# Two transformer blocks with attention, convolution, expert routing and gated recurrence

A Trainium2 kernel in Tile, and a series of changes to it. Each change is traced through the code, then its result is given.

The kernel runs 256 tokens of width 1024 through two blocks; the first joins attention and a convolution branch, then routes tokens to 32 experts. Most large products split each fp32 operand into a high and a low part and add three TensorE matmuls in PSUM, while VectorE and ScalarE evacuate and combine. Python generators interleave independent chains: `weave` advances a main stream of projections and steps a side stream such as `attention`. Weights, wide activations and half-width temporaries come from pools whose tags share slots (`raw`, `wk`, `hf`), and long-lived vectors sit in a constant pool. Dependencies are tracked per instruction in code order, so a read is ordered behind the writes that the code places before it.

## The inputs

The reference program's inputs, by name, type and shape:

~~~text
x: float32 [1, 256, 1024]
c: float32 [1, 1024]
w_ada: float32 [1, 1024, 6144]
b_ada: float32 [1, 6144]
g_norm1: float32 [1, 1024]
g_norm2: float32 [1, 1024]
w_in: float32 [1, 1024, 5120]
g_q: float32 [1, 64]
g_k: float32 [1, 64]
conv_w: float32 [1, 3, 512]
conv_b: float32 [1, 512]
w_pa: float32 [1, 512, 1024]
w_pb: float32 [1, 512, 1024]
w_o: float32 [1, 1024, 1024]
w_rg: float32 [1, 1024, 4]
b_rg: float32 [1, 4]
w_re: float32 [1, 1024, 32]
b_re: float32 [1, 32]
w1: float32 [1, 32, 1024, 512]
w3: float32 [1, 32, 1024, 512]
w2: float32 [1, 32, 512, 1024]
p_2: float32 [1, 1, 256, 256]
norm_mix_g_2: float32 [1, 1024]
w_in_2: float32 [1, 1024, 5640]
hg_lb_logits_2: float32 [2, 512]
hg_onorm_g_2: float32 [1, 128]
fox_f_bias_2: float32 [1, 8]
fox_q_norm_g_2: float32 [1, 64]
fox_k_norm_g_2: float32 [1, 64]
w_branch_a_2: float32 [1, 512, 1024]
w_branch_b_2: float32 [1, 512, 1024]
w_out_2: float32 [1, 1024, 1024]
norm_ffn_g_2: float32 [1, 1024]
w_ffn_gate_2: float32 [1, 1024, 2816]
w_ffn_up_2: float32 [1, 1024, 2816]
w_ffn_down_2: float32 [1, 2816, 1024]
norm_ple_g_2: float32 [1, 1024]
w_ple_gate_2: float32 [1, 1024, 1024]
w_ple_proj_2: float32 [1, 256, 1024]
~~~

## The kernel

This version passes the check below. Parts that the changes do not touch are left out, as marked.

~~~python
from contextlib import ExitStack
import numpy as np
import concourse.bass as bass
import concourse.tile as tile
from concourse import mybir
F32 = mybir.dt.float32
F32R = mybir.dt.float32r
BF16 = mybir.dt.bfloat16
I32 = mybir.dt.int32
AF = mybir.ActivationFunctionType
OP = mybir.AluOpType
AX = mybir.AxisListType
PSUM = bass.MemoryType.PSUM
P = 128
T = 256
D = 1024
NE = 32
CAP = 64
EPS = 1e-6
NEG = -1.0e30
D_FF = 2816
RAW, SPL = 7, 4
RING_KINDS = ["w"] * 4 + ["r"] * RAW + ["s"] * SPL + ["w"] * 2
PLE_AT = 1, 1
RING = len(RING_KINDS)
LN_EXP = "natural_log_exp_and_others"
TABLES = {AF.Ln: LN_EXP, AF.Exp: LN_EXP, AF.Abs: LN_EXP, AF.Sigmoid: "sigmoid_and_others",
          AF.Silu: "silu_and_others"}
INPUTS = [
    "x", "c", "w_ada", "b_ada", "g_norm1", "g_norm2", "w_in", "g_q", "g_k", "conv_w", "conv_b",
    "w_pa", "w_pb", "w_o", "w_rg", "b_rg", "w_re", "b_re", "w1", "w3", "w2", "p_2",
    "norm_mix_g_2", "w_in_2", "hg_lb_logits_2", "hg_onorm_g_2", "fox_f_bias_2",
    "fox_q_norm_g_2", "fox_k_norm_g_2", "w_branch_a_2", "w_branch_b_2", "w_out_2",
    "norm_ffn_g_2", "w_ffn_gate_2", "w_ffn_up_2", "w_ffn_down_2", "norm_ple_g_2",
    "w_ple_gate_2", "w_ple_proj_2",
]
def shape_constants():
    parts, at = [], {}
    def put(name, a):
        a = np.asarray(a, np.float32).reshape(P, -1)
        at[name] = (sum(q.shape[1] for q in parts), a.shape[1])
        parts.append(a)
    i = np.arange(P)
    put("ident", np.eye(P))
    put("every32", (i % 32 == 0).astype(np.float32))
    put("causal", np.where(i[None, :] <= i[:, None], 0.0, NEG))
    put("before", (i[:, None] < i[None, :]).astype(np.float32))
    pos = np.arange(T, dtype=np.float32)
    inv = (np.float32(500000.0) ** (-np.arange(0, 16, 2, dtype=np.float32) / np.float32(16)))
    ang = (pos[:, None] * inv[None, :].astype(np.float32)).astype(np.float32)
    cos, sin = np.cos(ang).reshape(2, P, 8), np.sin(ang).reshape(2, P, 8)
    put("cos", np.stack([cos, cos], 2).transpose(1, 0, 2, 3))
    put("sin", sin.transpose(1, 0, 2))
    put("iota", np.broadcast_to(np.arange(P), (P, P)))
    put("down4", np.broadcast_to(4.0 - np.arange(4), (P, 4)))
    put("down8", np.broadcast_to(8.0 - np.arange(8), (P, 8)))
    lv = []
    s, t = np.arange(32)[:, None], np.arange(32)[None, :]
    for m in (16, 8, 4, 2, 1):
        lv.append((s // (2 * m) == t // (2 * m)) & (s % (2 * m) < m) & (t % (2 * m) >= m))
    lv.append(s == t)
    lv = np.stack(lv, 0).astype(np.float32).transpose(1, 0, 2)
    put("levels", np.tile(lv, (4, 1, 1)))
# ... lines 64 to 68 left out
CONSTS, CONST_AT = shape_constants()
FIRST = sum(CONST_AT["every32"])
class Kernel:
    def __init__(self, ctx, tc, A, out, dbg=None, stop=None):
        self.tc, self.nc, self.A, self.out = tc, tc.nc, A, out
        self.scratch = tc.nc.dram_tensor("scratch", (NE, P, 4), F32, kind="Internal").ap()
        self.dbg = dbg or {}
        self.stop = stop
        pool = lambda name, bufs, **k: ctx.enter_context(tc.tile_pool(name=name, bufs=bufs, **k))
# ... lines 78 to 89 left out
    def raw(self):
        return self.raw_p.tile([P, 2048], F32, tag="raw", name="raw")
    def work(self, name="w", dt=F32):
        return self.wk.tile([P, 1024], dt, tag="wk", name=name)
    def spare(self, name):
        return self.wk.tile([P, 1024], F32, tag="xs", name=name, bufs=2)
    def half(self, name, dt=F32, n=512):
        return self.hf.tile([P, n], dt, tag="hf", name=name)
    def mm(self, dt=F32):
        return self.ps_mm.tile([P, 512], dt, tag="mm", name="mm")
    def pa(self):
        return self.ps_a.tile([P, 512], F32, tag="pa", name="pa")
    def at(self):
        return self.ps_b.tile([P, 512], F32, tag="pb", name="pb")
    def act(self, out, in_, func, **kw):
        nc, tc = self.nc, self.tc
        kept = mybir.DependencyInfo(mybir.DependencyClass.NoSync, mybir.DependencyReason.DATA)
        if TABLES[func] != self.tables:
            self.tables = TABLES[func]
            load = nc.scalar.preload_act_table_set(self.tables)
            if self.last_act is not None:
                tc.add_manual_dep(load.ins, self.last_act, kept, reason="order of activation tables")
            self.last_act = load.ins.name
        i = nc.scalar.activation(out=out, in_=in_, func=func, **kw)
        if self.last_act is not None:
            tc.add_manual_dep(i.ins, self.last_act, kept, reason="order of activation tables")
        self.last_act = i.ins.name
    def small(self, shape, name, bufs=None, dt=F32):
        return self.sm.tile(shape, dt, tag=name, name=name, **({"bufs": bufs} if bufs else {}))
    def c(self, name):
        o, n = CONST_AT[name]
        return self.cst[:, o:o + n]
    def dump(self, name, ap, dst=None):
        if name in self.dbg:
            self.nc.sync.dma_start(dst(self.dbg[name]) if dst else self.dbg[name], ap)
    def load_cols(self, W, c0, nk, ncol):
        return self.load_rows(W, 0, nk, c0, ncol)
# ... lines 127 to 137 left out
    def split_w(self, v):
        nc = self.nc
        a, b = v.shape[1], v.shape[2]
        hi = self.spl_p.tile([P, a, b], F32R, tag="hi", name="hi")
        lo = self.spl_p.tile([P, a, b], F32R, tag="lo", name="lo")
        nc.scalar.activation(out=hi, in_=v, func=AF.Copy)
        nc.vector.tensor_tensor(out=lo, in0=v, in1=hi.bitcast(F32), op=OP.subtract)
        return hi, lo
    def split_x(self, src, hi, lo):
        nc = self.nc
        nc.scalar.activation(out=hi, in_=src, func=AF.Copy)
        nc.vector.tensor_tensor(out=lo, in0=src, in1=hi.bitcast(F32), op=OP.subtract)
    def mm3(self, out, l, r, first, last, skip=False):
        nc = self.nc
        (lh, ll), (rh, rl) = l, r
        kw = {"skip_group_check": True} if skip else {}
        nc.tensor.matmul(out, lh, rh, start=first, stop=False, **kw)
        nc.tensor.matmul(out, lh, rl, start=False, stop=False, **kw)
        nc.tensor.matmul(out, ll, rh, start=False, stop=last, **kw)
    def stat(self, W, cols, xT, nk, consume):
        wide = 2048 // nk
        for c0 in range(cols[0], cols[1], wide):
            v = self.load_cols(W, c0, nk, min(wide, cols[1] - c0))
            for o in range(0, v.shape[2], 256):
                j = (c0 + o - cols[0]) // 256
                yield from self.stat_unit(v[:, :, o:o + 256], xT, nk, lambda ps: consume(j, ps))
    def stat_unit(self, v, xT, nk, consume):
        sub = 1024 // nk
        ps = self.mm()
        parts = {}
        for h in range(2):
            c = h * 128 // sub
            if c not in parts:
                parts[c] = self.split_w(v[:, :, c * sub:(c + 1) * sub])
            hi, lo = parts[c]
            o = (h * 128) % sub
            for k in range(nk):
                self.mm3(ps[:, h * 256:(h + 1) * 256], (hi[:, k, o:o + 128], lo[:, k, o:o + 128]), xT(k),
                         k == 0, k == nk - 1)
            if h == 1:
                consume(ps)
            yield
    def moving(self, W, c0, xT, nk, consume, split=()):
        split = list(split)
        ps = [self.mm(), self.mm()]
        for k0 in range(0, nk, 4):
            v = None if split else self.load_rows(W, k0, 4, c0, 512)
            last = k0 + 4 == nk
            parts = [self.split_w(v[:, s:s + 2, :]) for s in (0, 2)] if last else None
            order = [(t, s) for t in range(2) for s in (0, 2)] if last else [(t, s) for s in (0, 2) for t in range(2)]
            for i, (t, s) in enumerate(order):
                if not last and t == 0:
                    hi, lo = split.pop(0) if v is None else self.split_w(v[:, s:s + 2, :])
                elif last:
                    hi, lo = parts[s // 2]
# ... lines 193 to 199 left out
                if i % 2:
                    yield
    @staticmethod
    def weave(main, side, pace=1.0):
        due = 0.0
        for _ in main:
            due += pace
            while due >= 1.0:
                next(side, None)
                due -= 1.0
        for _ in side:
            pass
    @staticmethod
    def run_all(*gens):
        for g in gens:
            for _ in g:
                pass
# ... lines 217 to 229 left out
    def square_sum(self, ss, t, h, x=None):
        sq = self.half("sq")
        self.nc.scalar.activation(out=sq, in_=(x or self.xres)[t][:, h * 512:(h + 1) * 512], func=AF.Square,
                                  accum_out=ss[:, t, h:h + 1])
    def row_rstd(self, ss):
        s = self.small([P, 2], "rss2")
        self.nc.vector.tensor_tensor(out=s, in0=ss[:, :, 0], in1=ss[:, :, 1], op=OP.add)
        return self.rstd(s, D, [P, 2])
    def sums(self):
        return self.small([P, 2, 2], "rss")
    def operands(self, name="hT"):
        hi = [self.work(name + "h", F32R) for _ in range(2)]
        lo = [self.work(name + "l", F32R) for _ in range(2)]
        def xT(k):
            s = slice((k % 4) * 256, (k % 4) * 256 + 256)
            return hi[k // 4][:, s], lo[k // 4][:, s]
        return xT
# ... lines 247 to 262 left out
    def rstd_rows(self, r, name):
        nc = self.nc
        ps = self.at()
        for t in range(2):
            nc.tensor.matmul(ps[:, t * P:(t + 1) * P], r[:, t:t + 1].to_broadcast([P, P]), self.c("ident"),
                             start=True, stop=True)
        R = self.half(name)[:, 0:T]
        nc.scalar.activation(out=R, in_=ps[:, 0:T], func=AF.Copy)
        return R.unsqueeze(1).to_broadcast([P, 2, T])
    def first_norm(self):
# ... lines 273 to 284 left out
        for q0 in (0, 2):
            turned = []
            for q in (q0, q0 + 1):
# ... lines 288 to 293 left out
                turned.append(ps.rearrange("p (k t) -> p k t", k=2))
            yield
            for q, p3 in enumerate(turned):
                d = self.xnT[q0 // 2][:, 2 * q:2 * q + 2, :]
                if q == 0:
                    nc.vector.tensor_copy(d, p3)
                else:
                    nc.scalar.activation(out=d, in_=p3, func=AF.Copy)
            yield
    def modulate(self, ks, scale, shift, xT):
        nc = self.nc
# ... lines 305 to 312 left out
    def rows_of(self, name, groups, queue):
        n = sum(g[2] for g in groups)
        vec = self.const.tile([n, P], F32, name=name)
        o = 0
        for label, a, m in groups:
            a = a[0] if len(a.shape) == 3 else a
            queue.dma_start(vec[o:o + m], a.rearrange("a (k p) -> (a k) p", p=P))
            self.vat[label] = name, o, m
            o += m
        return vec
    def to_cols(self, name, vec):
        n = vec.shape[0]
        ps = self.at()
        self.nc.tensor.transpose(ps[:, :n], vec, self.c("ident")[:n, :n])
        self.cols[name] = self.const.tile([P, n], F32, name=name + "c")
        self.nc.vector.tensor_copy(self.cols[name], ps[:, :n])
    def consts(self):
        nc, A = self.nc, self.A
        self.vat, self.cols = {}, {}
        self.cin = self.const.tile([P, 8], F32, name="cin")
        nc.scalar.dma_start(self.cin, A["c"].rearrange("a (p k) -> (a p) k", k=8))
        self.cst = self.const.tile([P, CONSTS.shape[1]], F32, name="cst")
        nc.scalar.dma_start(self.cst[:, 0:FIRST], A["consts"][:, 0:FIRST])
        self.vec1 = self.rows_of("vec1", [("b1", A["b_ada"][:, 0:2048], 16), ("g_norm1", A["g_norm1"], 8)], nc.scalar)
        self.xres = [self.const.tile([P, D], F32, name=f"xres{t}") for t in range(2)]
# ... lines 338 to 340 left out
        sc = self.const.tile([P, 8], F32, name="silu_c")
        self.act(out=sc, in_=self.cin, func=AF.Silu)
        self.cb = self.const.tile([P, 8, 32], F32, name="cb")
        nc.vector.tensor_copy(self.cb, sc.unsqueeze(2).to_broadcast([P, 8, 32]))
    def consts_next(self):
        nc, A = self.nc, self.A
        self.wrt = self.const.tile([P, 8, 64], F32, name="wrt")
        nc.vector.memset(self.wrt, 0.0)
        nc.sync.dma_start(self.cst[:, FIRST:], A["consts"][:, FIRST:])
        self.gqk = self.const.tile([P, 2, 64], F32, name="gqk")
        self.gfx = self.const.tile([P, 2, 64], F32, name="gfx")
        self.gon = self.const.tile([P, 128], F32, name="gon")
        self.brt = self.const.tile([P, 36], F32, name="brt")
        self.fbias = self.const.tile([8, 1], F32, name="fbias")
        def spread(dst, name, n):
            nc.sync.dma_start(dst, A[name].to_broadcast([P, n]))
# ... lines 357 to 370 left out
    def consts_late(self):
        nc = self.nc
        tile_ = lambda name: self.const.tile([P, P], BF16, name=name)
# ... lines 374 to 382 left out
    def col(self, name):
        tile_, o, n = self.vat[name]
        return self.cols[tile_][:, o:o + n]
    def ada_load(self, j):
        w = self.A["w_ada"][0].rearrange("(p k) c -> p k c", k=8)
        out = []
        for half in range(2):
            v = self.raw().rearrange("p (k c) -> p k c", k=4)
            self.nc.sync.dma_start(v, w[:, 4 * half:4 * half + 4, 512 * j:512 * j + 512])
            out.append(v)
        return out
    def ada_product(self, v):
        nc = self.nc
        ps = self.pa()
        for half in range(2):
            for g in range(4):
                nc.tensor.matmul(ps[32 * g:32 * g + 32], self.cb[:, 4 * half + g, :], v[half][:, g, :],
                                 start=half == 0, stop=half == 1, tile_position=(0, 32 * g))
            yield
        row = self.half("adarow")
        nc.vector.tensor_copy(row, ps)
        self.ada_row = row
    def ada_cols(self, j, row, cols):
        nc = self.nc
        ps = self.at()
        for m in range(4):
            nc.tensor.matmul(ps[:, m:m + 1], row[:, m * P:(m + 1) * P], self.c("every32"), start=True, stop=True)
        o = 4 * (j % 6)
        nc.vector.tensor_tensor(out=cols[:, 4 * (j % 2):4 * (j % 2) + 4], in0=ps[:, 0:4],
                                in1=self.col("b1" if j < 4 else "b2")[:, o:o + 4], op=OP.add)
    def ada(self, j, cols=None, rows=None):
        nc = self.nc
        if rows is not None:
            b = self.half("brow")
            nc.gpsimd.dma_start(b, self.A["b_ada"][:, 512 * j:512 * j + 512].to_broadcast([P, 512]))
        self.run_all(self.ada_product(self.ada_load(j)))
        if cols is not None:
            self.ada_cols(j, self.ada_row, cols)
        else:
            ps = self.at()
            nc.tensor.matmul(ps, self.c("every32").to_broadcast([P, P]), self.ada_row, start=True, stop=True)
            nc.vector.tensor_tensor(out=rows[:, 512 * (j % 2):512 * (j % 2) + 512], in0=ps, in1=b, op=OP.add)
    def head_norm(self, ps, gain, dst, rms=None):
        nc = self.nc
        sq = self.half("hsq")
        nc.scalar.activation(out=sq, in_=ps, func=AF.Square, **({} if rms is None else {"scale": rms}))
        ss = self.small([P, 8], "hss")
        nc.vector.tensor_reduce(out=ss, in_=sq.rearrange("p (h d) -> p h d", h=8), axis=AX.X, op=OP.add)
# ... lines 431 to 450 left out
    def att_prep(self, qk, crow=None):
# ... lines 452 to 457 left out
        if crow is None:
            kT = self.work("kT").rearrange("p (h t) -> p h t", h=4)
            key = lambda h: kT[:, h // 2, :]
        else:
            kz = [self.work("kz").rearrange("p (h t) -> p h t", h=4) for _ in range(2)]
            for i, z in enumerate(kz):
# ... lines 464 to 471 left out
        def put(dst, p4, s, z):
            nc.vector.tensor_copy(dst[0:64, 0:4:2, s], p4[0:64, 2 * z:2 * z + 2])
            nc.scalar.activation(out=dst[64:128, 1:4:2, s], in_=p4[64:128, 2 * z:2 * z + 2], func=AF.Copy)
        for t in range(2):
            s = slice(t * P, (t + 1) * P)
            for half in range(2):
# ... lines 478 to 485 left out
                elif crow is None:
                    nc.vector.tensor_copy(kT[:, :, s], p4)
                else:
                    for z in range(2):
                        put(kz[z], p4, s, z)
                yield
    def attention(self, qk, vt, crow=None, ccol=None):
        nc = self.nc
        ident = self.c("ident")
        yield from self.att_prep(qk, crow)
        qz, key = self.att_q, self.att_key
        mx, nb, sm, rs = (self.small([P, 2, 8], n, 2) for n in ("a_mx", "a_nb", "a_sm", "a_rs"))
        units = [(0, range(0, 4)), (0, range(4, 8))] + [(1, range(2 * i, 2 * i + 2)) for i in range(4)]
        def scores(i):
            t, hs = units[i]
            L = P * (t + 1)
# ... lines 502 to 509 left out
        def softmax(i, pv):
            t, hs = units[i]
            n = len(hs)
            L = P * (t + 1)
            hsl = slice(hs[0], hs[0] + n)
            nc.vector.tensor_reduce(out=mx[:, t, hsl], in_=pv, axis=AX.X, op=OP.max)
            if ccol is None:
                nc.vector.tensor_scalar(out=nb[:, t, hsl], in0=mx[:, t, hsl], scalar1=-0.125, scalar2=None,
                                        op0=OP.mult)
                scale = 0.125
            else:
                cc = ccol[:, t, hsl]
                nc.vector.tensor_tensor(out=mx[:, t, hsl], in0=mx[:, t, hsl], in1=cc, op=OP.add)
# ... lines 523 to 533 left out
        def turn(pr):
            ps = self.at()
            pt = self.half("a_pt")
            for b in range(4):
                nc.tensor.transpose(ps[:, b * P:(b + 1) * P], pr[:, b * P:(b + 1) * P], ident)
            nc.scalar.activation(out=pt, in_=ps, func=AF.Copy)
            return pt
        def values(i, pt):
            t, hs = units[i]
            n = len(hs)
            ps = self.at()
            o = ps[:, 0:n * 64].rearrange("p (j t) -> p j t", j=n // 2)
            for i, h in enumerate(hs):
                e = 64 * (h % 2)
                for k in range(t + 1):
                    c = i * P * (t + 1) + k * P
                    nc.tensor.matmul(o[e:e + 64, i // 2, :], vt[:, k, 64 * h:64 * h + 64], pt[:, c:c + P],
                                     start=k == 0, stop=k == t)
            s = slice(t * P, (t + 1) * P)
            j = hs[0] // 2
            self.split_x(o, self.att_hi[:, j:j + n // 2, s], self.att_lo[:, j:j + n // 2, s])
        sc = scores(0)
        yield
        for i in range(6):
            nx = scores(i + 1) if i < 5 else None
            pr = softmax(i, sc)
            yield
            pt = turn(pr)
            yield
            values(i, pt)
            yield
            sc = nx
    def att_new(self):
        hi = self.work("ath", F32R).rearrange("p (k t) -> p k t", k=4)
        lo = self.work("atl", F32R).rearrange("p (k t) -> p k t", k=4)
        self.att_hi, self.att_lo = hi, lo
        return lambda k: (hi[:, k, :], lo[:, k, :])
    def merge(self, gate, Wa, ya, Wb, yb):
        nc = self.nc
        mh = [self.work("mh", F32R) for _ in range(2)]
        ml = [self.work("ml", F32R) for _ in range(2)]
        wa = wb = None
        for j in range(4):
            sig = [gate(br, j) for br in range(2)]
            if j % 2 == 0:
                wa = self.load_cols(Wa, j * 256, 4, 512)
                wb = self.load_cols(Wb, j * 256, 4, 512)
            o = (j % 2) * 256
            for w, y, s in ((wb, yb, sig[1]), (wa, ya, sig[0])):
                def cons(ps):
                    nc.vector.tensor_tensor(out=s, in0=ps, in1=s, op=OP.mult)
                self.run_all(self.stat_unit(w[:, :, o:o + 256], y, 4, cons))
            nc.vector.tensor_tensor(out=sig[0], in0=sig[0], in1=sig[1], op=OP.add)
            d = slice((j % 2) * 512, (j % 2) * 512 + 512)
            self.split_x(sig[0], mh[j // 2][:, d], ml[j // 2][:, d])
        def xT(k):
            s = slice((k % 4) * 256, (k % 4) * 256 + 256)
            return mh[k // 4][:, s], ml[k // 4][:, s]
        return xT
    def start(self, w_in, sc1, sh1, hT, proj):
        nc = self.nc
        w = {2: self.ada_load(2), 0: self.ada_load(0)}
        v = [self.load_rows(w_in, 0, 4, 512 * i, 512) for i in range(2)]
        for j in (3, 1):
            w[j] = self.ada_load(j)
        for i in range(2):
            self.load_rows(w_in, 4, 4, 512 * i, 512, ahead=True)
        def scale(h, row):
            k = slice(4 * h, 4 * h + 4)
            self.ada_cols(2 + h, row, sc1)
            nc.vector.scalar_tensor_tensor(out=sc1[:, k], in0=sc1[:, k], scalar=1.0, in1=self.col("g_norm1")[:, k],
                                           op0=OP.add, op1=OP.mult)
        self.to_cols("vec1", self.vec1)
        norm = self.first_norm()
        self.run_all(self.ada_product(w[2]))
        scale(0, self.ada_row)
        a = self.ada_product(w[0])
        next(a)
        next(norm)
        next(norm)
        self.run_all(a)
        q = proj(0, [self.split_w(v[0][:, s:s + 2]) for s in (0, 2)])
        self.ada_cols(0, self.ada_row, sh1)
        next(norm)
        self.modulate((0, 1), sc1, sh1, hT)
        next(q)
        self.modulate((2, 3), sc1, sh1, hT)
        next(q)
        next(norm)
        k = proj(1, [self.split_w(v[1][:, s:s + 2]) for s in (0, 2)])
        a, b = self.ada_product(w[3]), self.ada_product(w[1])
        self.run_all(a)
        row = self.ada_row
        self.run_all(b)
        scale(1, row)
        self.ada_cols(1, self.ada_row, sh1)
        self.modulate((4, 5, 6, 7), sc1, sh1, hT)
        for _ in range(2):
            next(k)
        return q, k
    def block1(self):
        nc, A = self.nc, self.A
        w_in = A["w_in"][0]
        col = lambda n: self.const.tile([P, 8], F32, name=n)
# ... lines 638 to 647 left out
        self.consts_late()
        self.run_all(*proj)
        self.run_all(self.moving(w_in, 1024, hT, 8,
                                 lambda t, ps: nc.scalar.activation(out=vt[:, t], in_=ps, func=AF.Copy)))
        for t in range(2):
            self.rope(t, qk[t])
            self.dump("qk1", qk[t], lambda d: d[t])
        ya = self.att_new()
        ybh = self.work("ybh", F32R)
        ybl = self.work("ybl", F32R)
        cv = {}
        def conv(j, ps):
            i, m = divmod(j, 2)
            if i == 0:
                cv["x", m] = self.half("cx")
                nc.scalar.activation(out=cv["x", m], in_=ps, func=AF.Copy)
            elif i == 1:
                u = self.half("cu", n=516).rearrange("p (j t) -> p j t", j=2)
                nc.vector.memset(u[:, :, 0:2], 0.0)
                nc.vector.tensor_tensor(out=u[:, :, 2:258], in0=ps.rearrange("p (j t) -> p j t", j=2),
                                        in1=cv["x", m].rearrange("p (j t) -> p j t", j=2), op=OP.mult)
                y = self.half("cy")
                for jj in range(2):
                    k = 2 * m + jj
                    s = slice(jj * 256, jj * 256 + 256)
                    w = [self.col("conv_w")[:, 4 * q + k:4 * q + k + 1] for q in range(3)]
                    nc.vector.tensor_scalar(out=y[:, s], in0=u[:, jj, 0:256], scalar1=w[0], scalar2=None, op0=OP.mult)
                    for q in (1, 2):
                        nc.vector.scalar_tensor_tensor(out=y[:, s], in0=u[:, jj, q:q + 256], scalar=w[q],
                                                       in1=y[:, s], op0=OP.mult, op1=OP.add)
                cv["y", m] = y
            else:
                y = cv["y", m]
                for jj in range(2):
                    k = 2 * m + jj
                    s = slice(jj * 256, jj * 256 + 256)
                    nc.vector.scalar_tensor_tensor(out=y[:, s], in0=y[:, s],
                                                   scalar=self.col("conv_b")[:, k:k + 1], in1=ps[:, s],
                                                   op0=OP.add, op1=OP.mult)
                d = slice(m * 512, m * 512 + 512)
                self.split_x(y, ybh[:, d], ybl[:, d])
        yb = lambda k: (ybh[:, k * 256:(k + 1) * 256], ybl[:, k * 256:(k + 1) * 256])
        row = {n: self.work(n) for n in ("ga1", "ga2")}
        self.ga2 = row["ga2"]
        conv_at = [(0, 0), (1, 2), (2, 1)]
        ada = [(4, dict(rows=row["ga1"])), (5, dict(rows=row["ga1"])), (6, dict(cols=self.sh2c)),
               (7, dict(cols=self.sh2c)), (8, dict(cols=self.sc2c)), (9, dict(cols=self.sc2c)),
               (10, dict(rows=row["ga2"])), (11, dict(rows=row["ga2"]))]
        def main():
            n = 0
            for i, b in conv_at:
                for j in range(2):
                    c0 = 1536 + 512 * b + 256 * j
                    yield from self.stat(w_in, (c0, c0 + 256), hT, 8, lambda _, ps: conv(2 * i + j, ps))
                    if (i, j) == PLE_AT:
                        yield from self.ple_proj()
                    for jj, kw in ada[n:n + (2 if n >= 4 else 1)]:
                        self.ada(jj, **kw)
                        n += 1
                        yield
        self.weave(main(), self.attention(qk, vt), 1.2)
        self.router_weights()
        def gate(br, j):
            v = self.load_cols(w_in, 3072 + br * D + j * 256, 8, 256)
            s = self.half("sig")
            self.run_all(self.stat_unit(v, hT, 8, lambda ps: self.act(out=s, in_=ps, func=AF.Sigmoid)))
            return s
        mT = self.merge(gate, A["w_pa"][0], ya, A["w_pb"][0], yb)
        ga1 = row["ga1"]
        ss = self.sums()
        self.x1 = [self.work("x1") for _ in range(2)]
        x1T = [self.spare("x1T") for _ in range(2)]
        for h in range(2):
            for k0 in (0, 4):
                self.load_rows(A["w_o"][0], k0, 4, 512 * h, 512, ahead=True)
        self.fetch_experts(4)
        for h in range(2):
            s = slice(h * 512, h * 512 + 512)
            def fin(t, ps):
                tmp = self.half("res")
                nc.vector.tensor_tensor(out=tmp, in0=ps, in1=ga1[:, s], op=OP.mult)
                x1 = self.x1[t]
                nc.vector.tensor_tensor(out=x1[:, s], in0=self.xres[t][:, s], in1=tmp, op=OP.add)
                ps = self.at()
                for j in range(4):
                    nc.tensor.transpose(ps[:, j * P:(j + 1) * P], x1[:, h * 512 + j * P:h * 512 + (j + 1) * P],
                                        self.c("ident"))
                self.square_sum(ss, t, h, self.x1)
                d = x1T[h].rearrange("p (j t) -> p j t", j=4)[:, :, t * P:(t + 1) * P]
                nc.vector.tensor_copy(d, ps.rearrange("p (j t) -> p j t", j=4))
                nc.gpsimd.tensor_copy(self.xres[t][:, s], x1[:, s])
            self.run_all(self.moving(A["w_o"][0], 512 * h, mT, 8, fin))
        for t in range(2):
            self.dump("x1", self.x1[t], lambda d: d[t])
        self.rstd2 = self.const.tile([P, 2], F32, name="rstd2")
        nc.vector.tensor_copy(self.rstd2, self.row_rstd(ss))
        self.router(x1T, self.rstd2)
    def router_weights(self):
        nc = self.nc
        self.g2c = g = self.const.tile([P, 8], F32, name="g2c")
        nc.vector.scalar_tensor_tensor(out=g, in0=self.sc2c, scalar=1.0, in1=self.gn2c, op0=OP.add,
                                       op1=OP.mult)
        ps = self.at()
        for k in range(8):
            nc.tensor.matmul(ps[:, 0:36], self.sh2c[:, k:k + 1].to_broadcast([P, P]), self.wrt[:, k, 0:36], start=k == 0,
                             stop=k == 7)
        nc.vector.tensor_tensor(out=self.brt, in0=ps[:, 0:36], in1=self.brt, op=OP.add)
        nc.vector.tensor_tensor(out=self.wrt, in0=self.wrt, in1=g.unsqueeze(2).to_broadcast([P, 8, 64]), op=OP.mult)
    def router(self, x1T, r):
# ... lines 757 to 765 left out
        self.lg = self.const.tile([P, 2, 36], F32, name="lg")
# ... lines 767 to 771 left out
    def routing(self):
# ... lines 773 to 775 left out
        t_ = lambda name, shape, dt=F32: self.const.tile(shape, dt, name=name)
        B = lambda a, n: a.unsqueeze(2).to_broadcast([P, 2, n])
# ... lines 778 to 845 left out
    def fetch_experts(self, n):
        while len(self.expert_q) < n and self.expert_next < len(self.expert_order):
# ... lines 848 to 857 left out
            for j, tag in enumerate(("hi", "lo")):
                if kind == "w":
                    v = self.work("ew").rearrange("p (k c) -> p k c", k=2)
                else:
                    v = self.spl_p.tile([P, 2, 512], F32, tag=tag, name=tag)
# ... lines 863 to 865 left out
    def expert_tile(self):
        v = self.expert_q.pop(0)
        self.fetch_experts(RING)
        return v
    def plan_experts(self):
        A = self.A
        self.expert_q, self.expert_order, self.expert_next = [], [], 0
        for e in range(0, NE, 2):
            for W, k0, c0 in ((A["w1"], 0, 0), (A["w1"], 4, 0), (A["w3"], 0, 0), (A["w3"], 4, 0), (A["w2"], 0, 0),
                              (A["w2"], 0, 512)):
                for i in range(2):
                    self.expert_order.append((W[0][e + i, k0 * P:(k0 + 4) * P], c0))
    def gather(self, E, X):
        nc = self.nc
        for k0 in (0, 4):
            ps = self.pa() if k0 else self.at()
            for k in range(k0, k0 + 4):
                o = ps[:, (k - k0) * P:(k - k0 + 1) * P]
                for t in range(2):
                    nc.tensor.matmul(o, self.x1[t][:, k * P:(k + 1) * P], E[:, t], start=t == 0, stop=t == 1)
                if k % 2:
                    nc.scalar.activation(out=X(k), in_=o, func=AF.Identity, scale=self.g2c[:, k:k + 1],
                                         bias=self.sh2c[:, k:k + 1])
                else:
                    nc.vector.tensor_scalar(out=X(k), in0=o, scalar1=self.g2c[:, k:k + 1],
                                            scalar2=self.sh2c[:, k:k + 1], op0=OP.mult, op1=OP.add)
    def moe(self):
# ... lines 893 to 895 left out
        X = self.moe_in(0)
        for e in range(0, NE, 2):
# ... lines 898 to 900 left out
            E = self.half("moeE")[:, 0:T].rearrange("p (t c) -> p t c", t=2)
# ... lines 902 to 907 left out
            if e + 2 < NE:
                X = self.moe_in(e + 2)
            self.moe_down(hid, ET, ws)
    def moe_in(self, e):
# ... lines 912 to 917 left out
        X = self.spare("moeX").rearrange("p (k c) -> p k c", k=8)
        self.gather(Er, lambda k: X[:, k])
        return X
    def moe_back(self, e, E):
# ... lines 922 to 927 left out
        ET = self.half("moeET", F32R)[:, 0:T]
# ... lines 929 to 970 left out
    def scatter(self, ET, yh, yl, sl):
        nc = self.nc
        for t in range(2):
            ps = self.pa()
            nc.tensor.matmul(ps, ET[:, t * P:(t + 1) * P], yh, start=True, stop=False)
            nc.tensor.matmul(ps, ET[:, t * P:(t + 1) * P], yl, start=False, stop=True)
            nc.vector.tensor_tensor(out=self.xres[t][:, sl], in0=self.xres[t][:, sl], in1=ps, op=OP.add)
# ... lines 978 to 988 left out
    def overflow_expert(self, e):
# ... lines 990 to 992 left out
        def piece(W, k, c0):
            v = self.half("ov_w")
            nc.sync.dma_start(v, W[bass.ds(e, 1), k * P:(k + 1) * P, c0:c0 + 512].rearrange("a p c -> p (a c)"))
            return v
        for off in (CAP, CAP + P):
# ... lines 998 to 1005 left out
            X = [self.half("ov_X").rearrange("p (k j) -> p k j", k=4) for _ in range(2)]
# ... lines 1007 to 1010 left out
            ET = self.half("ov_ET", F32R)
# ... lines 1012 to 1044 left out
    def block2(self):
# ... lines 1046 to 1053 left out
        r = self.const.tile([P, 2], F32, name="rstd3")
        nc.vector.tensor_copy(r, self.row_rstd(ss))
        R = self.rstd_rows(r, "rrow")
# ... lines 1057 to 1059 left out
        def eat_q(j, ps):
            s = slice(j * 512, j * 512 + 512)
            a = self.half("hgq_")
            nc.vector.tensor_tensor(out=three(a), in0=three(ps), in1=R, op=OP.mult)
            self.act(out=qs[:, s], in_=a, func=AF.Sigmoid)
            nc.vector.tensor_tensor(out=qs[:, s], in0=a, in1=qs[:, s], op=OP.mult)
        def eat_f(j, ps):
            s = slice(j * 512, j * 512 + 512)
            nc.vector.tensor_tensor(out=three(fs[:, s]), in0=three(ps), in1=R, op=OP.mult)
            self.act(out=fs[:, s], in_=fs[:, s], func=AF.Sigmoid)
        self.run_all(self.stat(w, (512, 1024), hT, 8, eat_f), self.stat(w, (0, 512), hT, 8, eat_q))
        qk = [self.work("fqk") for _ in range(2)]
        vt = self.work("fvt").rearrange("p (t c) -> p t c", t=2)
        hg = {}
        def fox_in():
            for i in range(2):
                yield from self.moving(w, 2048 + 512 * i, hT, 8, lambda t, ps: self.head_norm(
                    ps, self.gfx[:, i], qk[t][:, 512 * i:512 * i + 512], r[:, t:t + 1]))
            hg["c"] = self.fox_decay(w, hT, R)
            yield from self.moving(w, 3072, hT, 8, lambda t, ps: nc.scalar.activation(
                out=vt[:, t], in_=ps, func=AF.Copy, scale=r[:, t:t + 1]))
        self.weave(fox_in(), self.hgrn_scores(qs, fs, self.lbs, hg), 1.0)
# ... lines 1082 to 1084 left out
        crow, ccol = hg["c"]
        yb = self.att_new()
        ya = {}
        def rest_in():
            for c0, d in ((1024, vi), (1536, sg)):
                yield from self.moving(w, c0, hT, 8, lambda t, ps: nc.scalar.activation(
                    out=d[:, t], in_=ps, func=AF.Copy, scale=r[:, t:t + 1]))
            for br in range(2):
                for j in range(4):
                    g = gates[2 * br + j // 2][:, (j % 2) * 512:(j % 2) * 512 + 512]
                    c0 = 3592 + br * D + j * 256
                    yield from self.stat(w, (c0, c0 + 256), hT, 8,
                                         lambda _, ps: nc.vector.tensor_tensor(out=three(g), in0=three(ps), in1=R,
                                                                               op=OP.mult))
        def chains():
            att = self.attention(qk, vt, crow, ccol)
            for _ in range(12):
                next(att)
                yield
            o = yield from self.hgrn_out(hg, vi, sg)
            yield from att
            yield from self.hgrn_gate(o, sg, ya)
        self.weave(rest_in(), chains(), 1.25)
        for g in gates:
            self.act(out=g, in_=g, func=AF.Sigmoid)
        mT = self.merge(lambda br, j: gates[2 * br + j // 2][:, (j % 2) * 512:(j % 2) * 512 + 512],
                        A["w_branch_a_2"][0], ya["x"], A["w_branch_b_2"][0], yb)
        hT = self.operands("fT")
        ss = self.sums()
        self.residual(A["w_out_2"][0], mT, hT, ss)
        for t in range(2):
            self.dump("x3", self.xres[t], lambda d: d[t])
        hT, r = self.ffn(hT, self.row_rstd(ss))
        for h in range(2):
            s = slice(h * 512, h * 512 + 512)
            def fin(t, ps):
                g = self.half("res")
                self.act(out=g, in_=ps, func=AF.Sigmoid, scale=r[:, t:t + 1])
                nc.vector.tensor_tensor(out=g, in0=g, in1=self.proj[t][:, s], op=OP.mult)
                nc.vector.tensor_tensor(out=g, in0=g, in1=self.xres[t][:, s], op=OP.add)
                nc.sync.dma_start(self.out[0, t * P:(t + 1) * P, s], g)
            self.run_all(self.moving(A["w_ple_gate_2"][0], 512 * h, hT, 8, fin))
    def residual(self, W, xT, hT, ss):
        nc = self.nc
        for h in range(2):
            s = slice(h * 512, h * 512 + 512)
            def fin(t, ps):
                nc.vector.tensor_tensor(out=self.xres[t][:, s], in0=self.xres[t][:, s], in1=ps, op=OP.add)
                if t == 1:
                    self.turned(hT, h, self.col("norm_ffn_g_2"))
                self.square_sum(ss, t, h)
            self.run_all(self.moving(W, 512 * h, xT, 8, fin))
    def lower_bound(self):
        nc = self.nc
        l = self.col("hg_lb_logits_2").rearrange("p (a h) -> p a h", a=2)
        m = self.const.tile([P, 4], F32, name="lbm")
        nc.vector.tensor_tensor(out=m, in0=l[:, 0], in1=l[:, 1], op=OP.max)
        e = self.const.tile([P, 2, 4], F32, name="lbe")
# ... lines 1143 to 1147 left out
        lb = self.const.tile([P, 2, 4], F32, name="lb")
# ... lines 1149 to 1151 left out
    def hgrn_scores(self, qs, fs, lb, out):
# ... lines 1153 to 1167 left out
        self.dump("b", b)
        yield
        qp = [self.work("qp") for i in range(2)]
        kp = [self.work("kp") for i in range(2)]
# ... lines 1172 to 1174 left out
        S = [self.pa() for _ in range(2)]
# ... lines 1176 to 1180 left out
        ST = [self.work("ST") for _ in range(2)]
        acc = self.half("hgacc")[:, 0:256].rearrange("p (g t) -> p g t", g=8)
        def diag(l, kk, qq):
# ... lines 1184 to 1188 left out
            if l == 0:
                v.tensor_tensor(out=acc, in0=d, in1=mask, op=OP.mult)
            else:
                tmp = self.half("hgtmp")[:, 0:256].rearrange("p (g t) -> p g t", g=8)
                v.tensor_tensor(out=tmp, in0=d, in1=mask, op=OP.mult)
# ... lines 1194 to 1196 left out
        for li, m in enumerate((128, 64, 32, 16, 8, 4, 2, 1)):
# ... lines 1198 to 1207 left out
            nc.gpsimd.tensor_tensor(out=kv[:, :, 0, :], in0=kv[:, :, 0, :], in1=view(kf)[:, :, 0, :], op=OP.mult)
            yield
            if m == 128:
                S01 = self.at()
# ... lines 1212 to 1229 left out
        diag(5, kf, qs)
        yield
        for i in range(2):
            for r in range(4):
# ... lines 1234 to 1236 left out
    def hgrn_out(self, hg, vi, sg):
# ... lines 1238 to 1241 left out
        for t in range(2):
# ... lines 1243 to 1259 left out
            o_.append(o)
            yield
        return o_
    def hgrn_gate(self, o_, sg, out):
# ... lines 1264 to 1267 left out
        for t in range(2):
# ... lines 1269 to 1276 left out
            self.split_x(ps.rearrange("p (h t) -> p h t", h=4), hh[:, :, t * P:(t + 1) * P], hl[:, :, t * P:(t + 1) * P])
            yield
        out["x"] = lambda k: (hh[:, k, :], hl[:, k, :])
    def hg_diag(self, d, h, kk, qq):
        for i in range(2):
            for r in range(4):
                c = h * 256 + i * P + r * 32
                self.nc.tensor.matmul(d[32 * r:32 * r + 32, (i * 4 + h) * 32:(i * 4 + h) * 32 + 32], kk[:, c:c + 32],
                                      qq[:, c:c + 32], start=True, stop=True, skip_group_check=True,
                                      tile_position=(0, 32 * r))
    def fox_decay(self, w, hT, R):
# ... lines 1288 to 1312 left out
        ccol = self.const.tile([P, 2, 8], F32, name="fox_cc")
# ... lines 1314 to 1319 left out
    def ple_proj(self):
        nc, A = self.nc, self.A
        p = self.half("p_in").rearrange("p (t d) -> p t d", t=2)
        nc.gpsimd.dma_start(p, A["p_2"][0, 0].rearrange("(t p) d -> p t d", p=P))
        ps = self.at()
        for k in range(2):
            for t in range(2):
                nc.tensor.transpose(ps[:, k * 256 + t * P:k * 256 + (t + 1) * P], p[:, t, k * P:(k + 1) * P],
                                    self.c("ident"))
        ph, pl = self.half("p_h", F32R), self.half("p_l", F32R)
        self.split_x(ps, ph, pl)
        self.proj = [self.const.tile([P, D], F32, name=f"proj{t}") for t in range(2)]
        v = self.load_rows(A["w_ple_proj_2"][0], 0, 2, 0, D)
        w = [self.split_w(v[:, k:k + 1]) for k in range(2)]
        for t in range(2):
            for h in range(2):
                hs = slice(h * 512, h * 512 + 512)
                ps = self.mm()
                for k in range(2):
                    s = slice(k * 256 + t * P, k * 256 + (t + 1) * P)
                    self.mm3(ps, (ph[:, s], pl[:, s]), (w[k][0][:, 0, hs], w[k][1][:, 0, hs]), k == 0, k == 1)
                nc.scalar.activation(out=self.proj[t][:, hs], in_=ps, func=AF.Copy)
            yield
    def ffn(self, hT, r):
        nc, A = self.nc, self.A
        R = self.rstd_rows(r, "rrow")
# ... lines 1346 to 1349 left out
        for j in range(nj + 1):
            if j < nj:
                ps = []
                for w in (wg, wu):
                    v = self.load_cols(w, j * 256, 8, 256)
                    self.run_all(self.stat_unit(v, hT, 8, ps.append))
                g = self.half("ffg")
                nc.vector.tensor_tensor(out=g.rearrange("p (j t) -> p j t", j=2),
# ... lines 1358 to 1405 left out
def build(tc, A, out, dbg=None, stop=None):
    with ExitStack() as ctx:
        Kernel(ctx, tc, A, out, dbg, stop).run()
def kernel(**inputs):
# ... lines 1410 to 1414 left out
    A = {n: nc.dram_tensor(n, a.shape, mybir.dt.from_np(a.dtype), kind="ExternalInput").ap()
         for n, a in arrays.items()}
    out = nc.dram_tensor("out", (1, T, D), F32, kind="ExternalOutput").ap()
# ... lines 1418 to 1422 left out
~~~

## The check

Each version is built for the chip and then run in the instruction-level simulator with its race detector on. The run must end, and the outputs must be finite and agree with the reference within bounds. A version can fail by a data race (a PSUM bank conflict among them), a semaphore race, a deadlock, NaN or inf, wrong values, a read of memory that it has not written, or a refusal by the build. The simulator fills memory that was never written with NaN and refuses most reads of bytes that still belong to an earlier tile. Tile gives a tile its slot at its first write; tiles of one tag take their slots in the order in which the code first writes them, while other ready work may be reordered; a deadlock over slots is found when the kernel is built.

## Change 1, to the kernel above

~~~diff
--- before.py
+++ after.py
@@ -21,7 +21,8 @@
 D_FF = 2816
 RAW, SPL = 7, 4
 RING_KINDS = ["w"] * 4 + ["r"] * RAW + ["s"] * SPL + ["w"] * 2
-PLE_AT = 1, 1
+PLE_AT = 2, 1
+ADA_AT = (0, 1), (1, 0), (1, 1), (2, 0)
 RING = len(RING_KINDS)
 LN_EXP = "natural_log_exp_and_others"
 TABLES = {AF.Ln: LN_EXP, AF.Exp: LN_EXP, AF.Abs: LN_EXP, AF.Sigmoid: "sigmoid_and_others",
@@ -568,7 +569,7 @@
         lo = self.work("atl", F32R).rearrange("p (k t) -> p k t", k=4)
         self.att_hi, self.att_lo = hi, lo
         return lambda k: (hi[:, k, :], lo[:, k, :])
-    def merge(self, gate, Wa, ya, Wb, yb):
+    def merge(self, gate, Wa, ya, Wb, yb, side=iter(())):
         nc = self.nc
         mh = [self.work("mh", F32R) for _ in range(2)]
         ml = [self.work("ml", F32R) for _ in range(2)]
@@ -693,26 +694,30 @@
         ada = [(4, dict(rows=row["ga1"])), (5, dict(rows=row["ga1"])), (6, dict(cols=self.sh2c)),
                (7, dict(cols=self.sh2c)), (8, dict(cols=self.sc2c)), (9, dict(cols=self.sc2c)),
                (10, dict(rows=row["ga2"])), (11, dict(rows=row["ga2"]))]
+        def more():
+            for jj, kw in ada:
+                self.ada(jj, **kw)
+                yield
+        more = more()
         def main():
-            n = 0
             for i, b in conv_at:
                 for j in range(2):
                     c0 = 1536 + 512 * b + 256 * j
                     yield from self.stat(w_in, (c0, c0 + 256), hT, 8, lambda _, ps: conv(2 * i + j, ps))
                     if (i, j) == PLE_AT:
                         yield from self.ple_proj()
-                    for jj, kw in ada[n:n + (2 if n >= 4 else 1)]:
-                        self.ada(jj, **kw)
-                        n += 1
+                    if (i, j) in ADA_AT:
+                        next(more)
                         yield
         self.weave(main(), self.attention(qk, vt), 1.2)
-        self.router_weights()
         def gate(br, j):
             v = self.load_cols(w_in, 3072 + br * D + j * 256, 8, 256)
             s = self.half("sig")
             self.run_all(self.stat_unit(v, hT, 8, lambda ps: self.act(out=s, in_=ps, func=AF.Sigmoid)))
             return s
-        mT = self.merge(gate, A["w_pa"][0], ya, A["w_pb"][0], yb)
+        mT = self.merge(gate, A["w_pa"][0], ya, A["w_pb"][0], yb, more)
+        self.run_all(more)
+        self.router_weights()
         ga1 = row["ga1"]
         ss = self.sums()
         self.x1 = [self.work("x1") for _ in range(2)]
~~~

The change turns the eight `ada` calls into a generator `more`, steps it four times from `main` and drains it after `merge`, whose new `side` argument stays unread, and moves `ple_proj` and `router_weights` later. Two things are to be checked: whether `sh2c` and `sc2c` are fully written before `router_weights` reads them, and whether `ga2`, first written after `mh` and `ml`, still gets a `wk` slot.

`ada` holds eight entries, for `j` 4 to 11, and each step of `more` makes one call. Four of the six pairs that `main` visits are in `ADA_AT`, so calls 4 to 7 run there: both halves of `ga1`, then columns 0:4 and 4:8 of `sh2c` through `cols[:, 4 * (j % 2):4 * (j % 2) + 4]`. `self.run_all(more)` makes calls 8 to 11, of which 8 and 9 write the two halves of `sc2c`. `self.router_weights()` is the line after it. All eight columns of both tiles therefore have their writers ahead of the reads in code, and the tracked dependency holds the reads behind them.

`ga2` is first written by call 10, after `merge`. The `wk` tiles `ath`, `atl`, `ybh` and `ybl` have their last reads in the `stat_unit` products of `merge`, and none of those products needs `ga2`. Calls 8 and 9 claim no `wk` tile: `ada_load` takes `raw`, and `adarow` is `hf`. Four `wk` slots come free with no other claimant in front, so `ga2` gets a slot.

Verdict: it passes the check.

Result: the version passed the check.

## Change 2, to the kernel above

~~~diff
--- before.py
+++ after.py
@@ -21,7 +21,7 @@
 D_FF = 2816
 RAW, SPL = 7, 4
 RING_KINDS = ["w"] * 4 + ["r"] * RAW + ["s"] * SPL + ["w"] * 2
-PLE_AT = 1, 1
+PLE_AT = 2, 1
 RING = len(RING_KINDS)
 LN_EXP = "natural_log_exp_and_others"
 TABLES = {AF.Ln: LN_EXP, AF.Exp: LN_EXP, AF.Abs: LN_EXP, AF.Sigmoid: "sigmoid_and_others",
@@ -568,7 +568,7 @@
         lo = self.work("atl", F32R).rearrange("p (k t) -> p k t", k=4)
         self.att_hi, self.att_lo = hi, lo
         return lambda k: (hi[:, k, :], lo[:, k, :])
-    def merge(self, gate, Wa, ya, Wb, yb):
+    def merge(self, gate, Wa, ya, Wb, yb, side=iter(())):
         nc = self.nc
         mh = [self.work("mh", F32R) for _ in range(2)]
         ml = [self.work("ml", F32R) for _ in range(2)]
~~~

The change sets `PLE_AT` to `2, 1`, so that `ple_proj` runs after the last convolution product in `main`, and gives `merge` a `side` parameter that its body does not read. Two things are to be checked: whether `main` reaches the pair `(2, 1)` exactly once so that `self.proj` is written before `block2` reads it, and whether `p_in`, `p_h` and `p_l` find `hf` slots beside the tiles of `attention`.

`conv_at` gives `i` the values 0, 1, 2 and `j` runs over 0, 1, so `main` meets `(2, 1)` once, as its last pair. `ple_proj` then fills `self.proj[t][:, hs]` for two `t` and two halves of 512 columns, which covers both tiles. `for _ in main:` in `weave` runs `main` to its end, past both yields of `ple_proj` and on to `ada` entries 10 and 11. The reader is the last `fin` of `block2`, behind four complete writes.

At `(2, 1)` the last convolution call has already passed `cy` to `split_x`, so no `cx`, `cu` or `cy` is still to be read. In its loop `attention` leaves one tile pending at a yield: `pr` after `softmax`, `pt` after `turn`. With `p_in`, `p_h` and `p_l` that makes four. Across the inner yield of `ple_proj` it is `p_h`, `p_l`, `pr` and `pt`, again four. The `hf` tag already carries four at `(0, 1)`, where entry 5 holds `brow` and `adarow` beside two `cx` tiles. The slots suffice.

Verdict: it passes the check.

Result: the version passed the check.

## Change 3, on top of change 1

~~~diff
--- before.py
+++ after.py
@@ -21,8 +21,8 @@
 D_FF = 2816
 RAW, SPL = 7, 4
 RING_KINDS = ["w"] * 4 + ["r"] * RAW + ["s"] * SPL + ["w"] * 2
-PLE_AT = 2, 1
-ADA_AT = (0, 1), (1, 0), (1, 1), (2, 0)
+PLE_AT = 1, 1
+ADA_AT = ()
 RING = len(RING_KINDS)
 LN_EXP = "natural_log_exp_and_others"
 TABLES = {AF.Ln: LN_EXP, AF.Exp: LN_EXP, AF.Abs: LN_EXP, AF.Sigmoid: "sigmoid_and_others",
@@ -584,6 +584,7 @@
                 def cons(ps):
                     nc.vector.tensor_tensor(out=s, in0=ps, in1=s, op=OP.mult)
                 self.run_all(self.stat_unit(w[:, :, o:o + 256], y, 4, cons))
+                next(side, None)
             nc.vector.tensor_tensor(out=sig[0], in0=sig[0], in1=sig[1], op=OP.add)
             d = slice((j % 2) * 512, (j % 2) * 512 + 512)
             self.split_x(sig[0], mh[j // 2][:, d], ml[j // 2][:, d])
~~~

The change empties `ADA_AT`, returns `PLE_AT` to `1, 1`, and makes `merge` step `side` after each `stat_unit`, so that the `ada` calls run inside `merge`. Two things are to be checked: whether the `raw` and `hf` slots suffice while `wa`, `wb` and both `sig` tiles stay live across those calls, and whether all eight calls have written `ga1`, `ga2`, `sh2c` and `sc2c` before their readers.

`wa` and `wb` are 4 × 512 columns each, one `raw` tile of 2048, loaded at even `j` and still read at the odd `j` that follows. A gate's weights are split inside `gate`, before the products start. `ada_load` adds two `raw` tiles, which `ada_product` reads within the same call, so four are wanted at once and `RAW` counts 7. In `hf`, two `sig` tiles stand beside `brow` and `adarow`, which is four. `main` needs four as well at `(1, 1)`, here and in the passing kernel at the top, where `p_h` and `p_l` stand beside the two `cy` tiles kept for `i` = 2. Both tags have the room. In `wk`, the kernel at the top writes `ga1` and `ga2` before `merge` and so already holds both beside every tile of `merge`.

With `ADA_AT` empty, `main` never steps `more`. `merge` makes 4 × 2 `stat_unit` calls, and `next(side, None)` after each gives eight steps for eight entries: `ga1` in steps 1 and 2, `sh2c` in 3 and 4, `sc2c` in 5 and 6, `ga2` in 7 and 8. `self.run_all(more)` only resumes past the last `yield`. `self.router_weights()` and `fin` follow in code, so every reader has its writers ahead of it.

Verdict: it passes the check.

Result: the version passed the check.

## Change 4, on top of change 1

~~~diff
--- before.py
+++ after.py
@@ -584,6 +584,7 @@
                 def cons(ps):
                     nc.vector.tensor_tensor(out=s, in0=ps, in1=s, op=OP.mult)
                 self.run_all(self.stat_unit(w[:, :, o:o + 256], y, 4, cons))
+                next(side, None)
             nc.vector.tensor_tensor(out=sig[0], in0=sig[0], in1=sig[1], op=OP.add)
             d = slice((j % 2) * 512, (j % 2) * 512 + 512)
             self.split_x(sig[0], mh[j // 2][:, d], ml[j // 2][:, d])
@@ -710,6 +711,7 @@
                         next(more)
                         yield
         self.weave(main(), self.attention(qk, vt), 1.2)
+        self.router_weights()
         def gate(br, j):
             v = self.load_cols(w_in, 3072 + br * D + j * 256, 8, 256)
             s = self.half("sig")
~~~

The change makes `merge` step `side` after each `stat_unit` and adds a call of `router_weights` before `merge`, beside the one after it. Two things are to be checked: whether every column of `sc2c` and `sh2c` is written before each `router_weights` call reads it, and whether `wrt` and `brt` hold the gain and shift exactly once when `router` reads them.

`ADA_AT` names four pairs, so `main` steps `more` four times: entries 4 and 5 write `ga1`, and 6 and 7 write columns 0:4 and 4:8 of `self.sh2c`. The writers of `self.sc2c` are entries 8 and 9, the fifth and sixth steps. After `weave` the generator stands behind step four, and the added `self.router_weights()` is the next line. Its first instruction is a `scalar_tensor_tensor` with `in0=self.sc2c`, over all eight columns. Steps five and six come from `next(side, None)` inside `merge`, later in code, so those writes are ordered behind this read. The read meets eight columns that hold nothing, and the simulator refuses it.

`self.wrt` and `self.brt` are updated in place. With two calls the gain multiplies `wrt` twice, and `brt` gets a second shift product, built from weights already scaled. `router` would work on wrong logits. That second fault would show only when values are compared; the read of `sc2c` ends the run before it.

Verdict: it reads memory that it has not written, or goes out of bounds.

Result: the version read memory that it had not written, or went out of bounds.

~~~text
RuntimeError: Attempt to read data for sbuf tensor sc2c_101 (id: 16) accessed memory that's uninitialized
~~~

## Change 5, on top of change 1

~~~diff
--- before.py
+++ after.py
@@ -22,7 +22,7 @@
 RAW, SPL = 7, 4
 RING_KINDS = ["w"] * 4 + ["r"] * RAW + ["s"] * SPL + ["w"] * 2
 PLE_AT = 2, 1
-ADA_AT = (0, 1), (1, 0), (1, 1), (2, 0)
+ADA_AT = (0,0),(0, 1), (1, 0), (1, 1), (2, 0)
 RING = len(RING_KINDS)
 LN_EXP = "natural_log_exp_and_others"
 TABLES = {AF.Ln: LN_EXP, AF.Exp: LN_EXP, AF.Abs: LN_EXP, AF.Sigmoid: "sigmoid_and_others",
@@ -584,6 +584,7 @@
                 def cons(ps):
                     nc.vector.tensor_tensor(out=s, in0=ps, in1=s, op=OP.mult)
                 self.run_all(self.stat_unit(w[:, :, o:o + 256], y, 4, cons))
+                next(side, None)
             nc.vector.tensor_tensor(out=sig[0], in0=sig[0], in1=sig[1], op=OP.add)
             d = slice((j % 2) * 512, (j % 2) * 512 + 512)
             self.split_x(sig[0], mh[j // 2][:, d], ml[j // 2][:, d])
@@ -710,6 +711,7 @@
                         next(more)
                         yield
         self.weave(main(), self.attention(qk, vt), 1.2)
+        self.router_weights()
         def gate(br, j):
             v = self.load_cols(w_in, 3072 + br * D + j * 256, 8, 256)
             s = self.half("sig")
~~~

The change adds `(0,0)` to `ADA_AT`, makes `merge` step `side` after each `stat_unit`, and adds a `router_weights` call before `merge`, beside the one after it. Two things are to be checked: whether `wrt` and `brt` take the gain and shift exactly once before `router` uses them, and whether the five `ada` calls in `main` write all that the earlier `router_weights` call reads from `sc2c` and `sh2c`.

`router_weights` works in place: `self.brt` receives the shift product plus its old value, and `self.wrt` is multiplied by `g`. The function is now called both before and after `merge`, so `wrt` takes the gain twice, and the second shift product is formed from weights already scaled. Neither tile is right when `router` reads it. This fault lies in values, which are compared once the run has ended.

`ADA_AT` has five pairs, so `main` makes calls 4 to 8. Calls 6 and 7 fill both halves of `sh2c`. Call 8 writes `sc2c` at `4 * (8 % 2)`, which is columns 0:4. Columns 4:8 belong to call 9, and that is made by the first `next(side, None)` inside `merge`. The early `router_weights` stands before `merge`, and its first instruction reads `in0=self.sc2c` over all eight columns. Call 9 comes later in code, so its write is ordered behind that read. Four of the eight columns are unwritten there, and the simulator stops at this read, ahead of the doubled gain.

Verdict: it reads memory that it has not written, or goes out of bounds.

Result: the version read memory that it had not written, or went out of bounds.

~~~text
RuntimeError: Attempt to read data for sbuf tensor sc2c_101 (id: 16) accessed memory that's partially uninitialized
~~~
